# A change to a kernel

A Trainium2 kernel in Tile for eight cores. Each change is traced through the code before it is run; then its result is given, and at the end why.

## The inputs

From the reference program:

~~~python
D_MODEL = 1024
BATCH = 1
SEQ = 2048
DEPTH = 1
D_MIX = D_MODEL
D_CONV = D_MIX // 2
CONV_HEADS = 8
CONV_WIDTH = 3
D_POOL = D_MIX - D_CONV
POOL_WINDOWS = (2, 4, 8, 16)
N_POOL_GROUPS = len(POOL_WINDOWS)
D_POOL_GROUP = D_POOL // N_POOL_GROUPS
D_IN_PROJ = 3 * D_CONV + D_POOL
N_EXPERT_GROUPS = 4
EXPERTS_PER_GROUP = 8
N_EXPERTS = N_EXPERT_GROUPS * EXPERTS_PER_GROUP
TOP_K = 2
D_EXPERT = D_MODEL // 2
EXPERT_BLOCK = 128
D_PLE = 256
DEEPNORM_ALPHA = (2 * DEPTH) ** 0.25
DEEPNORM_BETA = (8 * DEPTH) ** -0.25
LN_EPS = 1e-5
kernel_name = "hybrid_conv_pool_hmoe_encoder"
_drawn_inputs = setup_float32
def setup_float32(seed: int = 0) -> dict:
    key = jax.random.key(0)
    ks = jax.random.split(key, 32)
    L, D = DEPTH, D_MODEL
    def nrm(k, shape, scale):
        return jax.random.normal(k, shape, jnp.float32) * scale
    return {
        "x": nrm(ks[0], (BATCH, SEQ, D), 1.0),
        "p": nrm(ks[1], (DEPTH, BATCH, SEQ, D_PLE), 1.0),
        "ln0_g": 1.0 + nrm(ks[2], (D,), 0.02),
        "ln0_b": nrm(ks[3], (D,), 0.02),
        "w_in": nrm(ks[4], (L, D, D_IN_PROJ), D ** -0.5),
        "b_in": nrm(ks[5], (L, D_IN_PROJ), 0.02),
        "conv_w": nrm(ks[6], (L, CONV_WIDTH, D_CONV), CONV_WIDTH ** -0.5),
        "pool_w": nrm(ks[7], (L, N_POOL_GROUPS, D_POOL_GROUP, D_POOL_GROUP), D_POOL_GROUP ** -0.5),
        "pool_scale": 1.0 + nrm(ks[8], (L, D_POOL), 0.02),
        "w_o": nrm(ks[9], (L, D_MIX, D), DEEPNORM_BETA * D_MIX ** -0.5),
        "ln1_g": 1.0 + nrm(ks[10], (L, D), 0.02),
        "ln1_b": nrm(ks[11], (L, D), 0.02),
        "w_router_group": nrm(ks[12], (L, D, N_EXPERT_GROUPS), D ** -0.5),
        "b_router_group": nrm(ks[13], (L, N_EXPERT_GROUPS), 0.01),
        "w_router_expert": nrm(ks[14], (L, N_EXPERT_GROUPS, D, EXPERTS_PER_GROUP), D ** -0.5),
        "b_router_expert": nrm(ks[15], (L, N_EXPERT_GROUPS, EXPERTS_PER_GROUP), 0.01),
        "w1": nrm(ks[16], (L, N_EXPERTS, D, D_EXPERT), D ** -0.5),
        "w3": nrm(ks[17], (L, N_EXPERTS, D, D_EXPERT), D ** -0.5),
        "w2": nrm(ks[18], (L, N_EXPERTS, D_EXPERT, D), DEEPNORM_BETA * D_EXPERT ** -0.5),
        "w_ple_gate": nrm(ks[19], (L, D, D), D ** -0.5),
        "b_ple_gate": nrm(ks[20], (L, D), 0.02),
        "w_ple_proj": nrm(ks[21], (L, D_PLE, D), DEEPNORM_BETA * D_PLE ** -0.5),
        "ln2_g": 1.0 + nrm(ks[22], (L, D), 0.02),
        "ln2_b": nrm(ks[23], (L, D), 0.02),
    }
def setup_float32(seed=0):
    import zlib
    import numpy as np
    out = dict(_drawn_inputs(seed))
    spreads = {}
    factors = {'b_in': 14.907,
     'pool_scale': 16.711,
     'b_router_group': 26.774,
     'b_router_expert': 21.541,
     'b_ple_gate': 29.364,
     'ln2_g': 22.755,
     'ln2_b': 23.357,
     'ln0_b': 4.147}
    for name, (base, spread) in spreads.items():
        noise = np.random.default_rng([zlib.crc32(name.encode()), seed]).standard_normal(out[name].shape)
        drawn = base * np.exp(spread * noise) if base else spread * noise
        out[name] = __import__('jax').numpy.asarray(drawn.astype(out[name].dtype))
    for name, factor in factors.items():
        out[name] = (out[name] * factor).astype(out[name].dtype)
    return out
def setup_inputs():
    return {k: jnp.asarray(v).astype(jnp.bfloat16) for k, v in setup_float32(0).items()}
~~~

## The kernel

This version passes the check below. Parts that the changes do not touch are left out, as marked.

~~~python
import numpy as np
import concourse.bass as bass
import concourse.tile as tile
from concourse import mybir
from concourse.libnrt import PhysicalAddress
from concourse.replica_groups import get_dma_mask_from_physical, logical_to_physical_core_id
from concourse.kernels.custom_comms.mesh import tile_mesh_allgather_device, tile_mesh_alltoall_device
F32 = mybir.dt.float32
BF = mybir.dt.bfloat16
I32 = mybir.dt.int32
U32 = mybir.dt.uint32
F16 = mybir.dt.float16
OP = mybir.AluOpType
ACT = mybir.ActivationFunctionType
AX = mybir.AxisListType
ALPHA = float(2 ** 0.25)
EPS = 1e-5
RG = [list(range(8))]
WINDOWS = (2, 4, 8, 16)
def input_shard_spec():
    return {"p": (None, None, ("core_a", "core_b", "hbm"), None)}
def _tables():
# ... lines 23 to 25 left out
    off = 0
    def put(name, a):
        nonlocal off
        a = np.asarray(a, np.float32)
        parts.append(a)
        cols[name] = (off, off + a.shape[1])
        off += a.shape[1]
# ... lines 33 to 52 left out
    return np.concatenate(parts, axis=1).astype(np.float32), cols, core, sel
def kernel(tc, ins, outs):
    nc = tc.nc
    V, S, G, T = nc.vector, nc.scalar, nc.gpsimd, nc.tensor
# ... lines 57 to 64 left out
    with es:
        cp = es.enter_context(tc.tile_pool(name="const", bufs=1))
        wp = es.enter_context(tc.tile_pool(name="wts", bufs=13))
        xr = es.enter_context(tc.tile_pool(name="xr", bufs=1))
        sb = es.enter_context(tc.tile_pool(name="sb", bufs=2))
        sm = es.enter_context(tc.tile_pool(name="small", bufs=2))
        dp = es.enter_context(tc.tile_pool(name="dram", bufs=1, space=bass.MemoryType.DRAM))
        pp = es.enter_context(tc.tile_pool(name="psum", bufs=6, space=bass.MemoryType.PSUM))
        pc = es.enter_context(tc.tile_pool(name="psumc", bufs=2, space=bass.MemoryType.PSUM))
        chain = ("fp_", "tp1", "lg", "mt", "mp", "rk", "ip", "tpp")
        def bank(shape, dt, name):
            return (pc if name in chain else pp).tile(shape, dt, name=name, tag="b")
        x = ins["x"]
        xt = [cp.tile([128, 1024], BF, name=f"x{h}", tag="xs", bufs=2) for h in range(2)]
        xh = sb.tile([128, 1024], BF, name="xh", tag="t2", bufs=3)
        ct = cp.tile([128, tab.shape[1]], F32, name="ct")
        x0d = nc.sync.dma_start(out=xt[0][:], in_=x[0, bass.ds(pid * 256, 128), :])
        nc.scalar.dma_start(out=xh[0:8, :], in_=x[0, bass.ds((pid * 256 + 2040) % 2048, 8), :])
        nc.scalar.dma_start(out=xh[8:16, :], in_=x[0, bass.ds((pid * 256 + 256) % 2048, 8), :])
        x1d = nc.sync.dma_start(out=xt[1][:], in_=x[0, bass.ds(pid * 256 + 128, 128), :])
        nc.sync.dma_start(out=ct[:], in_=tab_d[:, :])
        def C(name):
            a, b = cols[name]
            return ct[:, a:b]
        stg = cp.tile([48, 128], BF, name="stg")
        r0 = 0
        for src in (ins["ln0_g"][:], ins["ln0_b"][:], ins["b_in"][0, :], ins["pool_scale"][0, :]):
# ... lines 92 to 95 left out
        fv = cp.tile([128, 48], F32, name="fv")
        g0T, b0T, binT, pscT = fv[:, 0:8], fv[:, 8:16], fv[:, 16:32], fv[:, 32:36]
        cwf = fv[:, 36:48].rearrange("p (j c) -> p j c", c=4)
        def rowvec(name, src, n=1024, eng=G, **kw):
            t_ = cp.tile([128, n], BF, name=name, **kw)
            eng.dma_start(out=t_[:], in_=src.unsqueeze(0).broadcast_to([128, n]))
            return t_
        paced = [x0d, x1d]
        def after(i, j, why):
            tc.add_manual_dep(i.ins, j.ins.name, mybir.DependencyInfo(mybir.DependencyClass.Sync, mybir.DependencyReason.DATA), reason=why)
        def behind(i, j):
            tc.add_manual_dep(i.ins, j.ins.name, mybir.DependencyInfo(mybir.DependencyClass.NoSync, mybir.DependencyReason.DATA), reason="order")
        gate = []
        def w_dma(dst, src):
            nk = src.shape[1]
            for q in range(2):
                ks = slice(q * nk // 2, (q + 1) * nk // 2)
                i = nc.sync.dma_start(out=dst[:, ks, :], in_=src[:, ks, :])
                if gate:
                    after(i, gate.pop(), "gate weights")
                if len(paced) >= 3:
                    after(i, paced[-3], "pace weights")
                paced.append(i)
        def load_w(src, name):
            t_ = wp.tile([128, 4096], BF, name=name, tag="w")
            w_dma(t_[:].rearrange("p (a n) -> p a n", n=src.shape[-1]), src)
            return t_
        win = {}
        for u in (3, 0, 2, 1):
            win[u] = load_w(ins["w_in"][0, :, u * 512:(u + 1) * 512].rearrange("(k p) n -> p k n", p=128), f"win{u}")
        crt = cp.tile([128, 66], F32, name="crt")
        G.dma_start(out=crt[:], in_=core_d[bass.ds(pid, 1), :].broadcast_to([128, 66]))
        pw = cp.tile([128, 4, 128], BF, name="pw")
        G.dma_start(out=pw[:], in_=ins["pool_w"][0].rearrange("g c d -> c g d"))
        wo = [load_w(ins["w_o"][0, u * 512:(u + 1) * 512, :].rearrange("(k p) n -> p k n", p=128), f"wo{u}") for u in range(2)]
        g0R = rowvec("g0R", ins["ln0_g"][:], tag="gb", bufs=2)
        b0R = rowvec("b0R", ins["ln0_b"][:], tag="gb", bufs=2)
        g1R = rowvec("g1R", ins["ln1_g"][0, :], eng=nc.sync)
        b1R = rowvec("b1R", ins["ln1_b"][0, :], eng=nc.sync)
        wrb = cp.tile([128, 8, 36], BF, name="wrb")
# ... lines 136 to 138 left out
        wr = cp.tile([128, 8, 36], F32, name="wr")
        G.tensor_copy(out=wr[:], in_=wrb[:])
        brb = cp.tile([128, 36], BF, name="brb")
        nc.sync.dma_start(out=brb[:, 0:4], in_=ins["b_router_group"][0:1, :].broadcast_to([128, 4]))
        nc.sync.dma_start(out=brb[:, 4:36], in_=ins["b_router_expert"][0].rearrange("g e -> (g e)").unsqueeze(0).broadcast_to([128, 32]))
        br = cp.tile([128, 36], F32, name="br")
        G.tensor_copy(out=br[:], in_=brb[:])
        bgr = cp.tile([1, 1024], BF, name="bgr")
        nc.sync.dma_start(out=bgr[:], in_=ins["b_ple_gate"][0:1, :])
        wpg = [load_w(ins["w_ple_gate"][0, u * 512:(u + 1) * 512, :].rearrange("(k p) n -> p k n", p=128), f"wpg{u}") for u in range(2)]
        wppt = wp.tile([128, 4096], BF, name="wpp", tag="w")
        wpp = wppt[:, 0:2048].rearrange("p (k n) -> p k n", n=1024)
        w_dma(wpp, ins["w_ple_proj"][0].rearrange("(k p) n -> p k n", p=128))
        pt = cp.tile([128, 2, 256], BF, name="pt")
        nc.sync.dma_start(out=pt[:], in_=ins["p"][0, 0].rearrange("(h p) c -> p h c", p=128))
        self_ = cp.tile([32, 4], F32, name="self")
        G.dma_start(out=self_[:], in_=sel_d[bass.ds(pid, 1), :, :].rearrange("o e g -> (o e) g"))
        selb = cp.tile([32, 4], BF, name="selb")
        G.tensor_copy(out=selb[:], in_=self_[:])
        XD = [dp.tile([1024, 1024], BF, name=f"X{h}") for h in range(2)]
        ew = {}
        et = {}
        def load_e(g, j):
            e = pid + g * 8
            src = ins[("w1", "w3", "w2")[j]][0, bass.ds(e, 1), :, :].rearrange("o (k p) n -> p (o k) n", p=128)
            et[g, j] = load_w(src, f"e{g}{j}")
            ew[g, j] = et[g, j][:].rearrange("p (k n) -> p k n", n=(512, 512, 1024)[j])
        for g, j in ((0, 0), (0, 1), (0, 2), (1, 0)):
            load_e(g, j)
        identb = cp.tile([128, 128], BF, name="identb")
        S.copy(out=identb[:], in_=C("ident"))
        ltrib = cp.tile([128, 128], BF, name="ltrib")
        G.tensor_copy(out=ltrib[:], in_=C("ltri"))
        onesb = cp.tile([128, 128], BF, name="onesb")
        G.memset(onesb[:], 1.0)
        def ln_mv(src, mv, n=128):
            st = sm.tile([128, 2, 6], F32, name="st")
            for i in range(2):
                V.bn_stats(out=st[:n, i, :], in_=src[:n, i * 512:(i + 1) * 512])
            V.bn_aggr(out=mv, in_=st[:n, :, :])
        def rsqrt(var, n):
            ve = sm.tile([128, 2, n], F32, name="ve")
            V.tensor_scalar(out=ve[:, 0, :], in0=var, scalar1=EPS, scalar2=None, op0=OP.add)
            it = sm.tile([128, n], I32, name="it")
            V.tensor_scalar(out=it[:], in0=ve[:, 0, :].bitcast(I32), scalar1=1, scalar2=None, op0=OP.logical_shift_right)
            rs = sm.tile([128, n], F32, name="rs")
            V.tensor_scalar(out=rs[:].bitcast(I32), in0=it[:], scalar1=-1.0, scalar2=float(0x5F1FFFF9), op0=OP.mult, op1=OP.add)
            V.tensor_scalar(out=ve[:, 1, :], in0=ve[:, 0, :], scalar1=-0.703952253, scalar2=None, op0=OP.mult)
            V.tensor_scalar(out=ve[:, 0, :], in0=ve[:, 0, :], scalar1=-0.5, scalar2=None, op0=OP.mult)
            nt = sm.tile([128, n], F32, name="nt")
            for j, c in ((1, 0.703952253 * 2.38924456), (0, 1.5)):
                if n == 1:
                    V.tensor_scalar(out=nt[:], in0=rs[:], scalar1=rs[:, 0:1], scalar2=ve[:, j, 0:1], op0=OP.mult, op1=OP.mult)
                else:
                    V.tensor_tensor(out=nt[:], in0=rs[:], in1=rs[:], op=OP.mult)
                    V.tensor_tensor(out=nt[:], in0=nt[:], in1=ve[:, j, :], op=OP.mult)
                V.scalar_tensor_tensor(out=rs[:], in0=nt[:], scalar=c, in1=rs[:], op0=OP.add, op1=OP.mult)
            return rs
        x0Tt = xr.tile([128, 4096], BF, name="x0T", tag="sB")
        x0T = x0Tt[:, 0:2176].rearrange("p (k n) -> p k n", n=272)
        mv3 = cp.tile([128, 3, 2], F32, name="mv3")
        V.memset(mv3[:], 1.0)
        for i, (src, n) in enumerate(((xt[0], 128), (xh, 16), (xt[1], 128))):
            ln_mv(src, mv3[:n, i, :], n)
        rs3 = rsqrt(mv3[:, :, 1], 3)
        fp_ = bank([128, 48], BF, "fp_")
        T.transpose(fp_[:], stg[:], identb[:48, :48])
        V.tensor_copy(out=fv[:], in_=fp_[:])
        nb = sm.tile([128, 1], F32, name="nb")
        V.scalar_tensor_tensor(out=nb[:], in0=mv3[:, 2, 0:1], scalar=-1.0, in1=rs3[:, 2:3], op0=OP.mult, op1=OP.mult)
        for i, (src, n) in enumerate(((xt[0], 128), (xh, 16), (xt[1], 128))):
            xn = sb.tile([128, 1024], BF, name="xn", tag="t2", bufs=3)
# ... lines 211 to 232 left out
        def resid(h):
            i = 2 * h
            a = cp.tile([128, 1024], F32, name=f"ax0_{h}")
            i_ = V.scalar_tensor_tensor(out=a[:], in0=xt[h][:], scalar=mv3[:, i, 0:1], in1=g0R[:], op0=OP.subtract, op1=OP.mult)
            behind(i_, last_ev)
            V.scalar_tensor_tensor(out=a[:], in0=a[:], scalar=rs3[:, i:i + 1], in1=b0R[:], op0=OP.mult, op1=OP.add)
            ax0.append(a)
        yTt = xr.tile([128, 4096], BF, name="yT", tag="sA")
        yT = yTt[:, 0:2048].rearrange("p (h k n) -> p h k n", h=2, k=8)
        def zmm(dst, u, c, xs):
            w = win[u][:].rearrange("p (k n) -> p k n", n=512)
            for k in range(8):
                T.matmul(dst, lhsT=w[:, k, c * 128:(c + 1) * 128], rhs=xs[:, k, :], start=(k == 0), stop=(k == 7))
        def mixer(h):
            xs = x0T[:, :, h * 128:h * 128 + 144]
            msk = crt[:, 64 + h:65 + h]
            e0 = 0 if h == 0 else 136
            u4 = sb.tile([128, 4, 144], F32, name="u4", bufs=1)
            for q in range(2):
                up = bank([128, 2, 144], F32, "up")
                for c in range(2):
                    zmm(up[:, c, :], 3, 2 * q + c, xs)
                for c in range(2):
                    S.activation(out=u4[:, 2 * q + c, :], in_=up[:, c, :], func=ACT.Identity, bias=binT[:, 12 + 2 * q + c:13 + 2 * q + c], scale=1.0)
            V.tensor_scalar(out=u4[:, :, e0:e0 + 8], in0=u4[:, :, e0:e0 + 8], scalar1=msk, scalar2=None, op0=OP.mult)
            hh = sb.tile([128, 4, 144], F32, name="hh", bufs=1)
            v = sb.tile([128, 4, 144], F32, name="v", bufs=1)
            y = sb.tile([128, 4, 128], F32, name="y", bufs=1)
            for c in range(4):
                    p_ = bank([128, 3, 144], F32, "pz")
                    for j, u in ((0, 0), (1, 2), (2, 1)):
                        zmm(p_[:, j, :], u, c, xs)
                    S.activation(out=hh[:, c, :], in_=p_[:, 0, :], func=ACT.Identity, bias=binT[:, c:c + 1], scale=1.0)
                    V.scalar_tensor_tensor(out=v[:, c, :], in0=p_[:, 1, :], scalar=binT[:, 8 + c:9 + c], in1=hh[:, c, :], op0=OP.add, op1=OP.mult)
                    V.tensor_scalar(out=v[:, c, e0:e0 + 8], in0=v[:, c, e0:e0 + 8], scalar1=msk, scalar2=None, op0=OP.mult)
                    S.activation(out=y[:, c, :], in_=v[:, c, 7:135], func=ACT.Copy, scale=cwf[:, 0, c:c + 1])
                    V.scalar_tensor_tensor(out=y[:, c, :], in0=v[:, c, 8:136], scalar=cwf[:, 1, c:c + 1], in1=y[:, c, :], op0=OP.mult, op1=OP.add)
                    V.scalar_tensor_tensor(out=y[:, c, :], in0=v[:, c, 9:137], scalar=cwf[:, 2, c:c + 1], in1=y[:, c, :], op0=OP.mult, op1=OP.add)
                    V.scalar_tensor_tensor(out=yT[:, h, c, :], in0=p_[:, 2, 8:136], scalar=binT[:, 4 + c:5 + c], in1=y[:, c, :], op0=OP.add, op1=OP.mult)
            cur, n = u4, 144
            pd = sb.tile([128, 4, 128], BF, name="pd", bufs=1)
            zp = bank([128, 4, 128], F32, "zp")
            te = 0 if h == 0 else 120
            for c, w in enumerate(WINDOWS):
                st_ = w // 2
                n2 = n - st_
                nx = sb.tile([128, 4 - c, n2], F32, name=f"s{w}", bufs=1)
                src = cur[:, :, :] if c == 0 else cur[:, 1:, :]
                V.tensor_tensor(out=nx[:], in0=src[:, :, :n2], in1=src[:, :, st_:st_ + n2], op=OP.add)
                cur, n = nx, n2
                of = 8 - w // 2
                er = crt[:, h * 32 + c * 8:h * 32 + c * 8 + 8]
                V.tensor_tensor(out=nx[:, 0, of + te:of + te + 8], in0=nx[:, 0, of + te:of + te + 8], in1=er, op=OP.mult)
                V.scalar_tensor_tensor(out=pd[:, c, :], in0=nx[:, 0, of:of + 128], scalar=1.0 / w, in1=u4[:, c, 8:136], op0=OP.mult, op1=OP.subtract)
                T.matmul(zp[:, c, :], lhsT=pw[:, c, :], rhs=pd[:, c, :], start=True, stop=True)
            V.tensor_tensor(out=yT[:, h, 4:8, :], in0=zp[:], in1=pscT.unsqueeze(2).broadcast_to([128, 4, 128]), op=OP.mult)
        def route(h):
            mp = bank([128, 8, 4], F32, "mp")
            for r in range(8):
                T.matmul(mp[:, r, :], lhsT=mall[h][:, r, :], rhs=selb[:], start=True, stop=True)
            M = sm.tile([128, 32], F32, name="M")
            V.tensor_copy(out=M[:].rearrange("p (g r) -> p r g", g=4), in_=mp[:])
            Mb = sm.tile([128, 32], BF, name="Mb")
            V.tensor_copy(out=Mb[:], in_=M[:])
            inc = sm.tile([128, 32], F32, name="inc")
            V.tensor_tensor_scan(out=inc[:], data0=C("rmask"), data1=M[:], initial=0.0, op0=OP.mult, op1=OP.add)
            exc = sm.tile([128, 32], BF, name="exc")
            V.tensor_tensor(out=exc[:], in0=inc[:], in1=M[:], op=OP.subtract)
            rk = bank([128, 32], F32, "rk")
            T.matmul(rk[:], lhsT=ltrib[:], rhs=Mb[:], start=True, stop=False)
            T.matmul(rk[:], lhsT=onesb[:], rhs=exc[:], start=False, stop=True)
            mr = sm.tile([128, 32], F32, name="mr")
            V.tensor_tensor(out=mr[:], in0=M[:], in1=rk[:], op=OP.mult)
            rv = sm.tile([128, 8], F32, name="rv")
            V.tensor_reduce(out=rv[:], in_=mr[:].rearrange("p (g r) -> p r g", g=4), axis=AX.X, op=OP.add)
            B = sm.tile([128, 8, 4], F16, name="B")
            V.tensor_tensor(out=B[:], in0=M[:].rearrange("p (g r) -> p r g", g=4), in1=C("vals").unsqueeze(2).broadcast_to([128, 8, 4]), op=OP.mult)
            A = sb.tile([128, 8, 128], F16, name="A", tag="ad", bufs=1)
            V.tensor_tensor(out=A[:], in0=rv[:].unsqueeze(2).broadcast_to([128, 8, 128]), in1=C("iota").unsqueeze(1).broadcast_to([128, 8, 128]), op=OP.is_equal)
            ip = bank([128, 4], F32, "ip")
            for r in range(8):
                T.matmul(ip[:], lhsT=A[:, r, :], rhs=B[:, r, :], start=(r == 0), stop=(r == 7))
            idx = cp.tile([128, 4], I32, name=f"idx{h}")
            V.tensor_scalar(out=idx[:], in0=ip[:], scalar1=-1.0, scalar2=None, op0=OP.add)
            xgt = xr.tile([128, 4096], BF, name=f"xg{h}", tag=("sA", "sB")[h])
            xgt_.append(xgt)
            xg = xgt[:, 0:4096].rearrange("p (g n) -> p g n", n=1024)
            G.memset(xg, 0.0)
            for g in range(4):
                gi_ = G.indirect_dma_start(out=xg[:, g, :], out_offset=None, in_=XD[h][:, :], in_offset=bass.IndirectOffsetOnAxis(ap=idx[:, g:g + 1].bitcast(U32), axis=0), bounds_check=1023, oob_is_err=False)
                if h == 0 and g == 0:
                    gate.append(gi_)
            return xg, idx
        def up_phase(h, g):
            xg, idx = routed[h]
            w1, w3 = ew[g, 0], ew[g, 1]
            xT = sb.tile([128, 8, 128], BF, name="xT", tag="t2", bufs=3)
            for q in range(2):
                xp = bank([128, 4, 128], BF, "xp")
                for k in range(4):
                    T.transpose(xp[:, k, :], xg[:, g, (4 * q + k) * 128:(4 * q + k + 1) * 128], identb[:])
                if q == 0:
                    S.copy(out=xT[:, 0:4, :], in_=xp[:])
                else:
                    V.tensor_copy(out=xT[:, 4:8, :], in_=xp[:])
            hp = [bank([128, 4, 128], F32, "hp") for _ in range(2)]
            for j, w in ((0, w1), (1, w3)):
                for m in range(4):
                    for k in range(8):
                        T.matmul(hp[j][:, m, :], lhsT=w[:, k, m * 128:(m + 1) * 128], rhs=xT[:, k, :], start=(k == 0), stop=(k == 7))
            sl = sb.tile([128, 512], F32, name="sl", tag="sl")
            S.activation(out=sl[:], in_=hp[0][:].rearrange("p m n -> p (m n)"), func=ACT.Silu)
            hT = sb.tile([128, 4, 128], BF, name="hT")
            V.tensor_tensor(out=hT[:].rearrange("p m n -> p (m n)"), in0=sl[:], in1=hp[1][:].rearrange("p m n -> p (m n)"), op=OP.mult)
            return hT
        def down_phase(h, g, hT):
            xg, idx = routed[h]
            w2 = ew[g, 2]
            ys = sb.tile([128, 1024], BF, name="ys", tag="ys", bufs=3)
            for n in range(2):
                yp = bank([128, 512], F32, "yp")
                for m in range(4):
                    T.matmul(yp[:], lhsT=hT[:, m, :], rhs=w2[:, m, n * 512:(n + 1) * 512], start=(m == 0), stop=(m == 3))
                if n == 0:
                    S.copy(out=ys[:, 0:512], in_=yp[:])
                else:
                    V.tensor_copy(out=ys[:, 512:1024], in_=yp[:])
            G.indirect_dma_start(out=XD[h][:, :], out_offset=bass.IndirectOffsetOnAxis(ap=idx[:, g:g + 1].bitcast(U32), axis=0), in_=ys[:], in_offset=None, bounds_check=1023, oob_is_err=False)
        def ple(h):
            for n in range(2):
                ns = slice(n * 512, (n + 1) * 512)
                gt = bank([128, 512], F32, "gt")
                pj = bank([128, 512], F32, "pj")
                for k in range(8):
                    w = wpg[k // 4][:].rearrange("p (k n) -> p k n", n=1024)
                    T.matmul(gt[:], lhsT=x1Tb[h][:, k, :], rhs=w[:, k % 4, ns], start=(k == 0), stop=False)
                T.matmul(gt[:], lhsT=onesb[0:1, :], rhs=bgr[0:1, ns], start=False, stop=True)
                for k in range(2):
                    T.matmul(pj[:], lhsT=pT[:, k, h * 128:(h + 1) * 128], rhs=wpp[:, k, ns], start=(k == 0), stop=(k == 1))
                sg = sb.tile([128, 512], F32, name="sg", tag="sl")
                S.activation(out=sg[:], in_=gt[:], func=ACT.Tanh, scale=0.5)
                G.tensor_scalar(out=sg[:], in0=sg[:], scalar1=0.5, scalar2=0.5, op0=OP.mult, op1=OP.add)
                V.tensor_tensor(out=sg[:], in0=sg[:], in1=pj[:], op=OP.mult)
                V.scalar_tensor_tensor(out=base[h][:, ns], in0=base[h][:, ns], scalar=ALPHA, in1=sg[:], op0=OP.mult, op1=OP.add)
        def ship_back(h):
            rc = spare[h]
            with tc.collective(replica_groups=RG, shared_outs=rc, sems=2, stream=f"r{h}") as cc:
                for n in range(2):
                    inc = cc.remote_dma_broadcast_einops(rc[n], XD[h][:, n * 512:(n + 1) * 512], remote_sem=cc.sems[n], rearrange="R (S t) f -> S t R f", sizes={"t": 128})
                    cc.wait_inc(cc.sems[n], inc, acquire=[rc[n]])
            return rc
        def combine(h, rc):
            dg = sb.tile([128, 8, 128], BF, name="dg", tag="ad", bufs=1)
            for c in range(8):
                V.tensor_scalar(out=dg[:, c, :], in0=identb[:], scalar1=gate8[h][:, c:c + 1], scalar2=None, op0=OP.mult)
            t2 = base[h]
            st = sm.tile([128, 2, 6], F32, name="st")
            for n in range(2):
                ns = slice(n * 512, (n + 1) * 512)
                fp = bank([128, 512], F32, "fp")
                for c in range(8):
                    i_ = T.matmul(fp[:], lhsT=dg[:, c, :], rhs=rc[n][:, c, :], start=(c == 0), stop=(c == 7))
                if h == 1:
                    stores[0](n, i_)
                V.tensor_tensor(out=t2[:, ns], in0=t2[:, ns], in1=fp[:], op=OP.add)
                V.bn_stats(out=st[:, n, :], in_=t2[:, ns])
            mv = sm.tile([128, 2], F32, name="mv")
            V.bn_aggr(out=mv[:], in_=st[:])
            rs = rsqrt(mv[:, 1:2], 1)
            ot = sb.tile([128, 1024], BF, name="ot", tag="ys", bufs=3)
            oa = spare[2 + h]
            with tc.collective(replica_groups=RG, shared_outs=oa, sems=2, stream=f"o{h}") as cc:
                for n in range(2):
                    ns = slice(n * 512, (n + 1) * 512)
                    V.scalar_tensor_tensor(out=t2[:, ns], in0=t2[:, ns], scalar=mv[:, 0:1], in1=g2R[:, ns], op0=OP.subtract, op1=OP.mult)
                    V.scalar_tensor_tensor(out=ot[:, ns], in0=t2[:, ns], scalar=rs[:, 0:1], in1=b2R[:, ns], op0=OP.mult, op1=OP.add)
                for arm in tc.SwitchCoreId([mybir.EngineType.Pool]):
                    r = arm.logical % 8
                    t = logical_to_physical_core_id(arm.logical - r, arm.node_id_4)
                    to = PhysicalAddress.from_phys(t)
                    for n in range(2):
                        cc.remote_dma(oa[n][:, r, :], ot[:, n * 512:(n + 1) * 512], remote_sem=cc.sems[n], pid=to.pnc, routing_id=to.rid, dma_engine_mask=get_dma_mask_from_physical(arm.pa.phys, t))
                    if r == 0:
                        total = sum(get_dma_mask_from_physical(logical_to_physical_core_id(arm.logical + q, arm.node_id_4), t).bit_count() for q in range(8))
                        for n in range(2):
                            cc.wait_inc(cc.sems[n], total, acquire=[oa[n]])
            def store(n, dep=None):
                i = nc.sync.dma_start(out=out[0].rearrange("(r b t) f -> t r b f", r=8, b=2)[:, :, h, n * 512:(n + 1) * 512], in_=oa[n])
                if dep is not None:
                    after(i, dep, "store behind the exchange")
            if h == 0:
                stores.append(store)
            else:
                for n in range(2):
                    store(n)
# ... lines 428 to 430 left out
        routed = []
# ... lines 432 to 434 left out
        for h in range(2):
            mixer(h)
            resid(h)
            if h == 0:
                pT = cp.tile([128, 2, 256], BF, name="pT")
                for hh_ in range(2):
                    tp = bank([128, 2, 128], BF, "tpe")
                    for k in range(2):
                        T.transpose(tp[:, k, :], pt[:, hh_, k * 128:(k + 1) * 128], identb[:])
                    S.copy(out=pT[:, :, hh_ * 128:(hh_ + 1) * 128], in_=tp[:])
            if h == 1:
                routed.append(route(0))
                for g, j in ((2, 1), (2, 2), (3, 0), (3, 1), (3, 2)):
                    load_e(g, j)
                g2R = rowvec("g2R", ins["ln2_g"][0, :], eng=nc.sync)
                b2R = rowvec("b2R", ins["ln2_b"][0, :], eng=nc.sync)
            t1 = ax0[h]
            for n in range(2):
                mx = bank([128, 512], F32, "mx")
                for k in range(8):
                    w = wo[k // 4][:].rearrange("p (k n) -> p k n", n=1024)
                    T.matmul(mx[:], lhsT=yT[:, h, k, :], rhs=w[:, k % 4, n * 512:(n + 1) * 512], start=(k == 0), stop=(k == 7))
                V.scalar_tensor_tensor(out=t1[:, n * 512:(n + 1) * 512], in0=ax0[h][:, n * 512:(n + 1) * 512], scalar=ALPHA, in1=mx[:], op0=OP.mult, op1=OP.add)
            mv = sm.tile([128, 2], F32, name="mv")
            ln_mv(t1, mv[:])
# ... lines 460 to 463 left out
            sd = cp.tile([128, 1024], BF, name=f"send{h}", tag="xs", bufs=2)
            sdi = S.copy(out=sd[:], in_=x1[:])
            tile_mesh_allgather_device(tc, XD[h][:, :].rearrange("(r p) f -> r p f", p=128), sd[:], "R p f -> S R p f", replica_groups=RG, stream=f"x{h}")
            if h == 0:
                gate.append(sdi)
                for g, j in ((1, 1), (1, 2), (2, 0)):
                    load_e(g, j)
            base.append(x1)
            x1f = sb.tile([128, 8, 128], F32, name="x1f", tag="f4", bufs=1)
            xb = cp.tile([128, 8, 128], BF, name=f"x1T{h}")
            for q in range(2):
                tp = bank([128, 4, 128], F32, "tp1")
                for k in range(4):
                    T.transpose(tp[:, k, :], x1[:, (4 * q + k) * 128:(4 * q + k + 1) * 128], C("ident"))
                if q == 0:
                    S.copy(out=x1f[:, 0:4, :], in_=tp[:])
                    S.copy(out=xb[:, 0:4, :], in_=tp[:])
                else:
# ... lines 482 to 486 left out
            L = sm.tile([128, 44], F32, name="L")
            V.memset(L[:, 36:44], -1e30)
            V.tensor_tensor(out=L[:, 0:36], in0=lg[:], in1=br[:], op=OP.add)
            gp = sm.tile([128, 8], F32, name="gp")
            V.memset(gp[:, 4:8], -1e30)
            V.tensor_copy(out=gp[:, 0:4], in_=L[:, 0:4])
            g8 = sm.tile([128, 8], F32, name="g8")
            V.max(out=g8[:], in_=gp[:])
            gi = sm.tile([128, 8], U32, name="gi")
            V.max_index(out=gi[:], in_max=g8[:], in_values=gp[:])
            gif = sm.tile([128, 1], F32, name="gif")
            V.tensor_copy(out=gif[:], in_=gi[:, 0:1])
            th = sm.tile([128, 4], F32, name="th")
            V.tensor_scalar(out=th[:], in0=L[:, 0:4], scalar1=g8[:, 0:1], scalar2=0.5, op0=OP.subtract, op1=OP.mult)
            S.activation(out=th[:], in_=th[:], func=ACT.Tanh)
            den = sm.tile([128, 4], F32, name="den")
# ... lines 503 to 505 left out
            gw = sm.tile([128, 1], F32, name="gw")
            V.tensor_reduce(out=gw[:], in_=den[:], axis=AX.X, op=OP.add)
            V.reciprocal(out=gw[:], in_=gw[:])
            pen = sm.tile([128, 4], F32, name="pen")
            V.tensor_scalar(out=pen[:], in0=C("iota")[:, 0:4], scalar1=gif[:, 0:1], scalar2=None, op0=OP.is_equal)
            V.tensor_scalar(out=pen[:], in0=pen[:], scalar1=1e30, scalar2=-1e30, op0=OP.mult, op1=OP.add)
            me = sm.tile([128, 32], F32, name="me")
            V.tensor_tensor(out=me[:].rearrange("p (g e) -> p g e", e=8), in0=L[:, 4:36].rearrange("p (g e) -> p g e", e=8), in1=pen[:].unsqueeze(2).broadcast_to([128, 4, 8]), op=OP.add)
            e8 = sm.tile([128, 8], F32, name="e8")
            V.max(out=e8[:], in_=me[:])
            ei = sm.tile([128, 8], U32, name="ei")
            V.max_index(out=ei[:], in_max=e8[:], in_values=me[:])
            eif = sm.tile([128, 2], F32, name="eif")
            V.tensor_copy(out=eif[:], in_=ei[:, 0:2])
            oh = sm.tile([128, 2, 32], F32, name="oh")
            for j in range(2):
                V.tensor_scalar(out=oh[:, j, :], in0=C("iota")[:, 0:32], scalar1=eif[:, j:j + 1], scalar2=None, op0=OP.is_equal)
            msk = sm.tile([128, 32], BF, name="msk")
# ... lines 524 to 526 left out
            ms = cp.tile([32, 128], BF, name=f"ms{h}")
            V.tensor_copy(out=ms[:], in_=mt[:])
            ma = cp.tile([32, 8, 128], BF, name=f"mall{h}")
# ... lines 530 to 532 left out
            dd = sm.tile([128, 1], F32, name="dd")
            V.tensor_tensor(out=dd[:], in0=e8[:, 0:1], in1=e8[:, 1:2], op=OP.subtract)
            S.activation(out=dd[:], in_=dd[:], func=ACT.Tanh, scale=0.5)
            ww = sm.tile([128, 2], F32, name="ww")
# ... lines 537 to 539 left out
            gg = sm.tile([128, 32], F32, name="gg")
            V.tensor_scalar(out=gg[:], in0=oh[:, 0, :], scalar1=ww[:, 0:1], scalar2=None, op0=OP.mult)
            V.scalar_tensor_tensor(out=gg[:], in0=oh[:, 1, :], scalar=ww[:, 1:2], in1=gg[:], op0=OP.mult, op1=OP.add)
            g8c = cp.tile([128, 8], F32, name=f"g8c{h}")
            V.tensor_reduce(out=g8c[:], in_=gg[:].rearrange("p (g c) -> p c g", c=8), axis=AX.X, op=OP.add)
            gate8.append(g8c)
        ple(0)
        ple(1)
        routed.append(route(1))
        spare = [[t_[:].rearrange("p (r f) -> p r f", f=512) for t_ in q] for q in
                 ((wppt, xgt_[0]), (et[1, 0], et[1, 1]), (et[0, 0], et[0, 1]), (et[1, 2], et[2, 0]))]
        pend = None
        rcs = {}
        for h, g in [(h, g) for h in range(2) for g in range(4)]:
            hT = up_phase(h, g)
            if pend:
                down_phase(*pend)
                if pend[:2] == (0, 3):
                    rcs[0] = ship_back(0)
                if pend[:2] == (1, 0):
                    combine(0, rcs[0])
            pend = (h, g, hT)
        down_phase(*pend)
        combine(1, ship_back(1))
~~~

## The check

Each version is built for the chip and then run in the instruction-level simulator with its race detector on. The run must end, and the outputs must be finite and agree with the reference within bounds. A version can fail by a data race, a semaphore race, a deadlock, NaN or inf, wrong values, a read of memory that it has not written, or a refusal by the build. The simulator fills memory that was never written with NaN and refuses most reads of bytes that still belong to an earlier tile. Tile gives a tile its slot at its first write; tiles of one tag take their slots in the order in which the code first writes them, while other ready work may be reordered; a deadlock over slots is found when the kernel is built.

## Change 1, to the kernel above

~~~diff
--- before.py
+++ after.py
@@ -71,7 +71,7 @@
         dp = es.enter_context(tc.tile_pool(name="dram", bufs=1, space=bass.MemoryType.DRAM))
         pp = es.enter_context(tc.tile_pool(name="psum", bufs=6, space=bass.MemoryType.PSUM))
         pc = es.enter_context(tc.tile_pool(name="psumc", bufs=2, space=bass.MemoryType.PSUM))
-        chain = ("fp_", "tp1", "lg", "mt", "mp", "rk", "ip", "tpp")
+        chain = ("fp_", "tp1", "lg", "mt", "mp", "rk", "ip", "ipo")
         def bank(shape, dt, name):
             return (pc if name in chain else pp).tile(shape, dt, name=name, tag="b")
         x = ins["x"]
@@ -123,6 +123,8 @@
         win = {}
         for u in (3, 0, 2, 1):
             win[u] = load_w(ins["w_in"][0, :, u * 512:(u + 1) * 512].rearrange("(k p) n -> p k n", p=128), f"win{u}")
+        pt = cp.tile([128, 2, 256], BF, name="pt")
+        nc.sync.dma_start(out=pt[:], in_=ins["p"][0, 0].rearrange("(h p) c -> p h c", p=128))
         crt = cp.tile([128, 66], F32, name="crt")
         G.dma_start(out=crt[:], in_=core_d[bass.ds(pid, 1), :].broadcast_to([128, 66]))
         pw = cp.tile([128, 4, 128], BF, name="pw")
@@ -149,8 +151,6 @@
         wppt = wp.tile([128, 4096], BF, name="wpp", tag="w")
         wpp = wppt[:, 0:2048].rearrange("p (k n) -> p k n", n=1024)
         w_dma(wpp, ins["w_ple_proj"][0].rearrange("(k p) n -> p k n", p=128))
-        pt = cp.tile([128, 2, 256], BF, name="pt")
-        nc.sync.dma_start(out=pt[:], in_=ins["p"][0, 0].rearrange("(h p) c -> p h c", p=128))
         self_ = cp.tile([32, 4], F32, name="self")
         G.dma_start(out=self_[:], in_=sel_d[bass.ds(pid, 1), :, :].rearrange("o e g -> (o e) g"))
         selb = cp.tile([32, 4], BF, name="selb")
@@ -171,6 +171,8 @@
         G.tensor_copy(out=ltrib[:], in_=C("ltri"))
         onesb = cp.tile([128, 128], BF, name="onesb")
         G.memset(onesb[:], 1.0)
+        onesf = cp.tile([128, 4], F32, name="onesf")
+        G.memset(onesf[:], 1.0)
         def ln_mv(src, mv, n=128):
             st = sm.tile([128, 2, 6], F32, name="st")
             for i in range(2):
@@ -247,7 +249,9 @@
             xs = x0T[:, :, h * 128:h * 128 + 144]
             msk = crt[:, 64 + h:65 + h]
             e0 = 0 if h == 0 else 136
-            u4 = sb.tile([128, 4, 144], F32, name="u4", bufs=1)
+            ra = sb.tile([128, 2304], BF, name="ra", tag="xT")[:].bitcast(F32)
+            rb = sb.tile([128, 2304], BF, name="rb", tag="xT")[:].bitcast(F32)
+            u4 = ra[:, 0:576].rearrange("p (c n) -> p c n", n=144)
             for q in range(2):
                 up = bank([128, 2, 144], F32, "up")
                 for c in range(2):
@@ -255,9 +259,9 @@
                 for c in range(2):
                     S.activation(out=u4[:, 2 * q + c, :], in_=up[:, c, :], func=ACT.Identity, bias=binT[:, 12 + 2 * q + c:13 + 2 * q + c], scale=1.0)
             V.tensor_scalar(out=u4[:, :, e0:e0 + 8], in0=u4[:, :, e0:e0 + 8], scalar1=msk, scalar2=None, op0=OP.mult)
-            hh = sb.tile([128, 4, 144], F32, name="hh", bufs=1)
-            v = sb.tile([128, 4, 144], F32, name="v", bufs=1)
-            y = sb.tile([128, 4, 128], F32, name="y", bufs=1)
+            hh = ra[:, 576:1152].rearrange("p (c n) -> p c n", n=144)
+            v = rb[:, 0:576].rearrange("p (c n) -> p c n", n=144)
+            y = rb[:, 576:1088].rearrange("p (c n) -> p c n", n=128)
             for c in range(4):
                     p_ = bank([128, 3, 144], F32, "pz")
                     for j, u in ((0, 0), (1, 2), (2, 1)):
@@ -273,10 +277,11 @@
             pd = sb.tile([128, 4, 128], BF, name="pd", bufs=1)
             zp = bank([128, 4, 128], F32, "zp")
             te = 0 if h == 0 else 120
+            rc_ = sb.tile([128, 1024], F32, name="rc", tag="f4", bufs=1)
             for c, w in enumerate(WINDOWS):
                 st_ = w // 2
                 n2 = n - st_
-                nx = sb.tile([128, 4 - c, n2], F32, name=f"s{w}", bufs=1)
+                nx = (rc_[:, 0:4 * n2] if c == 0 else rc_[:, 572:572 + 3 * n2]).rearrange("p (c n) -> p c n", n=n2) if c < 2 else sb.tile([128, 4 - c, n2], F32, name=f"s{w}", bufs=1)
                 src = cur[:, :, :] if c == 0 else cur[:, 1:, :]
                 V.tensor_tensor(out=nx[:], in0=src[:, :, :n2], in1=src[:, :, st_:st_ + n2], op=OP.add)
                 cur, n = nx, n2
@@ -298,22 +303,62 @@
             V.tensor_tensor_scan(out=inc[:], data0=C("rmask"), data1=M[:], initial=0.0, op0=OP.mult, op1=OP.add)
             exc = sm.tile([128, 32], BF, name="exc")
             V.tensor_tensor(out=exc[:], in0=inc[:], in1=M[:], op=OP.subtract)
-            rk = bank([128, 32], F32, "rk")
-            T.matmul(rk[:], lhsT=ltrib[:], rhs=Mb[:], start=True, stop=False)
-            T.matmul(rk[:], lhsT=onesb[:], rhs=exc[:], start=False, stop=True)
+            rkt = bank([128, 2, 32], F32, "rk")
+            rk = rkt[:, 0, :]
+            T.matmul(rkt[:, 1, :], lhsT=onesb[:], rhs=Mb[:], start=True, stop=True)
+            T.matmul(rk, lhsT=ltrib[:], rhs=Mb[:], start=True, stop=False)
+            T.matmul(rk, lhsT=onesb[:], rhs=exc[:], start=False, stop=True)
             mr = sm.tile([128, 32], F32, name="mr")
-            V.tensor_tensor(out=mr[:], in0=M[:], in1=rk[:], op=OP.mult)
+            V.tensor_tensor(out=mr[:], in0=M[:], in1=rk, op=OP.mult)
             rv = sm.tile([128, 8], F32, name="rv")
             V.tensor_reduce(out=rv[:], in_=mr[:].rearrange("p (g r) -> p r g", g=4), axis=AX.X, op=OP.add)
             B = sm.tile([128, 8, 4], F16, name="B")
             V.tensor_tensor(out=B[:], in0=M[:].rearrange("p (g r) -> p r g", g=4), in1=C("vals").unsqueeze(2).broadcast_to([128, 8, 4]), op=OP.mult)
-            A = sb.tile([128, 8, 128], F16, name="A", tag="ad", bufs=1)
+            A = sb.tile([128, 8, 128], F16, name="A", tag="ad", bufs=2)
             V.tensor_tensor(out=A[:], in0=rv[:].unsqueeze(2).broadcast_to([128, 8, 128]), in1=C("iota").unsqueeze(1).broadcast_to([128, 8, 128]), op=OP.is_equal)
             ip = bank([128, 4], F32, "ip")
             for r in range(8):
                 T.matmul(ip[:], lhsT=A[:, r, :], rhs=B[:, r, :], start=(r == 0), stop=(r == 7))
             idx = cp.tile([128, 4], I32, name=f"idx{h}")
             V.tensor_scalar(out=idx[:], in0=ip[:], scalar1=-1.0, scalar2=None, op0=OP.add)
+            n4 = sm.tile([128, 4], F32, name="n4")
+            V.tensor_reduce(out=n4[:], in_=rkt[:, 1, :].rearrange("p (g r) -> p g r", g=4), axis=AX.X, op=OP.add)
+            o4 = sm.tile([128, 4], F32, name="o4")
+            V.tensor_scalar(out=o4[:], in0=n4[:], scalar1=-128.0, scalar2=0.0, op0=OP.add, op1=OP.max)
+            oc = sm.tile([128, 4], F32, name="oc")
+            V.tensor_tensor_scan(out=oc[:], data0=onesf[:], data1=o4[:], initial=0.0, op0=OP.mult, op1=OP.add)
+            os_ = sm.tile([128, 4], F32, name="os")
+            V.scalar_tensor_tensor(out=os_[:], in0=oc[:], scalar=-128.0, in1=o4[:], op0=OP.add, op1=OP.subtract)
+            mo = sm.tile([128, 32], F32, name="mo")
+            V.tensor_tensor(out=mo[:].rearrange("p (g r) -> p g r", g=4), in0=rk.rearrange("p (g r) -> p g r", g=4), in1=os_[:].unsqueeze(2).broadcast_to([128, 4, 8]), op=OP.add)
+            V.tensor_tensor(out=mo[:], in0=mo[:], in1=M[:], op=OP.mult)
+            ro = sm.tile([128, 8], F32, name="ro")
+            V.tensor_reduce(out=ro[:], in_=mo[:].rearrange("p (g r) -> p r g", g=4), axis=AX.X, op=OP.add)
+            BO = sm.tile([128, 8, 5], F16, name="BO")
+            V.scalar_tensor_tensor(out=BO[:, :, 0:4], in0=mr[:].rearrange("p (g r) -> p r g", g=4), scalar=128.0, in1=B[:], op0=OP.is_ge, op1=OP.mult)
+            bs = sm.tile([128, 8], F32, name="bs")
+            V.tensor_reduce(out=bs[:], in_=BO[:, :, 0:4], axis=AX.X, op=OP.add)
+            V.tensor_copy(out=BO[:, :, 4], in_=bs[:])
+            AO = sb.tile([128, 8, 128], F16, name="AO", tag="ad", bufs=2)
+            V.tensor_tensor(out=AO[:], in0=ro[:].unsqueeze(2).broadcast_to([128, 8, 128]), in1=C("iota").unsqueeze(1).broadcast_to([128, 8, 128]), op=OP.is_equal)
+            ipo = bank([128, 5], F32, "ipo")
+            for r in range(8):
+                T.matmul(ipo[:], lhsT=AO[:, r, :], rhs=BO[:, r, :], start=(r == 0), stop=(r == 7))
+            idxo = cp.tile([128, 5], I32, name=f"idxo{h}")
+            V.tensor_scalar(out=idxo[:], in0=ipo[:], scalar1=-1.0, scalar2=None, op0=OP.add)
+            fl = sm.tile([128, 4], F32, name="fl")
+            V.tensor_scalar(out=fl[:], in0=o4[:], scalar1=1.0, scalar2=None, op0=OP.min)
+            wd = sm.tile([128, 8], F32, name="wd")
+            V.tensor_scalar(out=wd[:, 0:4], in0=fl[:], scalar1=oc[:, 3:4], scalar2=128.0, op0=OP.mult, op1=OP.min)
+            V.tensor_scalar(out=wd[:, 4:8], in0=fl[:], scalar1=510.0, scalar2=2.0, op0=OP.mult, op1=OP.add)
+            V.tensor_scalar(out=n4[:], in0=n4[:], scalar1=128.0, scalar2=2.0, op0=OP.min, op1=OP.max)
+            V.tensor_tensor(out=wd[:, 0:4], in0=wd[:, 0:4], in1=n4[:], op=OP.add)
+            wi = cp.tile([128, 8], I32, name=f"wi{h}")
+            V.tensor_copy(out=wi[:], in_=wd[:])
+            ms_ = []
+            for q in range(2):
+                rg = [T.value_load(wi[0:1, 4 * q + g:4 * q + g + 1], min_val=1, max_val=(256, 512)[q]) for g in range(4)]
+                ms_.append(T.move_shape([T.shape_register(h * 8 + q * 4 + g) for g in range(4)], [[(1, r_)] for r_ in rg]))
             xgt = xr.tile([128, 4096], BF, name=f"xg{h}", tag=("sA", "sB")[h])
             xgt_.append(xgt)
             xg = xgt[:, 0:4096].rearrange("p (g n) -> p g n", n=1024)
@@ -322,42 +367,62 @@
                 gi_ = G.indirect_dma_start(out=xg[:, g, :], out_offset=None, in_=XD[h][:, :], in_offset=bass.IndirectOffsetOnAxis(ap=idx[:, g:g + 1].bitcast(U32), axis=0), bounds_check=1023, oob_is_err=False)
                 if h == 0 and g == 0:
                     gate.append(gi_)
-            return xg, idx
-        def up_phase(h, g):
-            xg, idx = routed[h]
-            w1, w3 = ew[g, 0], ew[g, 1]
-            xT = sb.tile([128, 8, 128], BF, name="xT", tag="t2", bufs=3)
+            xgo = sb.tile([128, 1024], BF, name="xgo", tag="t2", bufs=3)
+            G.memset(xgo[:], 0.0)
+            G.indirect_dma_start(out=xgo[:], out_offset=None, in_=XD[h][:, :], in_offset=bass.IndirectOffsetOnAxis(ap=idxo[:, 4:5].bitcast(U32), axis=0), bounds_check=1023, oob_is_err=False)
+            return xg, idx, idxo, xgo, ms_
+        def dyn(h, q, g, dst, w, mv, **kw):
+            sr = T.shape_register(h * 8 + q * 4 + g)
+            i = T.matmul(dst.shape_from_register(sr), lhsT=w, rhs=mv.shape_from_register(sr), **kw)
+            behind(i, routed[h][4][q])
+        def turn(src, dst):
             for q in range(2):
                 xp = bank([128, 4, 128], BF, "xp")
                 for k in range(4):
-                    T.transpose(xp[:, k, :], xg[:, g, (4 * q + k) * 128:(4 * q + k + 1) * 128], identb[:])
+                    T.transpose(xp[:, k, :], src[:, (4 * q + k) * 128:(4 * q + k + 1) * 128], identb[:])
                 if q == 0:
-                    S.copy(out=xT[:, 0:4, :], in_=xp[:])
+                    S.copy(out=dst[:, 0:4, :], in_=xp[:])
                 else:
-                    V.tensor_copy(out=xT[:, 4:8, :], in_=xp[:])
-            hp = [bank([128, 4, 128], F32, "hp") for _ in range(2)]
-            for j, w in ((0, w1), (1, w3)):
-                for m in range(4):
-                    for k in range(8):
-                        T.matmul(hp[j][:, m, :], lhsT=w[:, k, m * 128:(m + 1) * 128], rhs=xT[:, k, :], start=(k == 0), stop=(k == 7))
-            sl = sb.tile([128, 512], F32, name="sl", tag="sl")
-            S.activation(out=sl[:], in_=hp[0][:].rearrange("p m n -> p (m n)"), func=ACT.Silu)
-            hT = sb.tile([128, 4, 128], BF, name="hT")
-            V.tensor_tensor(out=hT[:].rearrange("p m n -> p (m n)"), in0=sl[:], in1=hp[1][:].rearrange("p m n -> p (m n)"), op=OP.mult)
+                    V.tensor_copy(out=dst[:, 4:8, :], in_=xp[:])
+        def turn_shared(h):
+            xTo = sb.tile([128, 1024], BF, name="xTo", tag="t2", bufs=3)
+            turn(routed[h][3], xTo[:].rearrange("p (k n) -> p k n", n=128))
+            return xTo[:].rearrange("p (k n) -> p k n", n=128)
+        def up_phase(h, g):
+            xg = routed[h][0]
+            w1, w3 = ew[g, 0], ew[g, 1]
+            xT = sb.tile([128, 2304], BF, name="xT", tag="xT")[:, 0:2048].rearrange("p (k n) -> p k n", n=256)
+            turn(xg[:, g, :], xT[:, :, 0:128])
+            S.copy(out=xT[:, :, 128:256], in_=shared[h])
+            hT = sb.tile([128, 4, 256], BF, name="hT")
+            for q in range(2):
+                hp = [bank([128, 2, 256], F32, "hp") for _ in range(2)]
+                for j, w in ((0, w1), (1, w3)):
+                    for m in range(2):
+                        for k in range(8):
+                            dyn(h, 0, g, hp[j][:, m, :], w[:, k, (2 * q + m) * 128:(2 * q + m + 1) * 128], xT[:, k, :], start=(k == 0), stop=(k == 7))
+                sl = sb.tile([128, 512], F32, name="sl", tag="sl")
+                S.activation(out=sl[:], in_=hp[0][:].rearrange("p m n -> p (m n)"), func=ACT.Silu)
+                V.tensor_tensor(out=hT[:, 2 * q:2 * q + 2, :].rearrange("p m n -> p (m n)"), in0=sl[:], in1=hp[1][:].rearrange("p m n -> p (m n)"), op=OP.mult)
             return hT
         def down_phase(h, g, hT):
-            xg, idx = routed[h]
+            xg, idx, idxo = routed[h][:3]
             w2 = ew[g, 2]
-            ys = sb.tile([128, 1024], BF, name="ys", tag="ys", bufs=3)
-            for n in range(2):
-                yp = bank([128, 512], F32, "yp")
-                for m in range(4):
-                    T.matmul(yp[:], lhsT=hT[:, m, :], rhs=w2[:, m, n * 512:(n + 1) * 512], start=(m == 0), stop=(m == 3))
-                if n == 0:
-                    S.copy(out=ys[:, 0:512], in_=yp[:])
-                else:
-                    V.tensor_copy(out=ys[:, 512:1024], in_=yp[:])
-            G.indirect_dma_start(out=XD[h][:, :], out_offset=bass.IndirectOffsetOnAxis(ap=idx[:, g:g + 1].bitcast(U32), axis=0), in_=ys[:], in_offset=None, bounds_check=1023, oob_is_err=False)
+            for b in range(2):
+                ys = sb.tile([128, 1024], BF, name="ys", tag="ys", bufs=4)
+                for n in range(2):
+                    yp = bank([128, 512], F32, "yp")
+                    for m in range(4):
+                        if b == 0:
+                            T.matmul(yp[:], lhsT=hT[:, m, 0:128], rhs=w2[:, m, n * 512:(n + 1) * 512], start=(m == 0), stop=(m == 3))
+                        else:
+                            dyn(h, 1, g, yp[:], hT[:, m, 128:256], w2[:, m, n * 512:(n + 1) * 512], start=(m == 0), stop=(m == 3))
+                    if n + b == 1:
+                        V.tensor_copy(out=ys[:, n * 512:(n + 1) * 512], in_=yp[:])
+                    else:
+                        S.copy(out=ys[:, n * 512:(n + 1) * 512], in_=yp[:])
+                ix = idx if b == 0 else idxo
+                G.indirect_dma_start(out=XD[h][:, :], out_offset=bass.IndirectOffsetOnAxis(ap=ix[:, g:g + 1].bitcast(U32), axis=0), in_=ys[:], in_offset=None, bounds_check=1023, oob_is_err=False)
         def ple(h):
             for n in range(2):
                 ns = slice(n * 512, (n + 1) * 512)
@@ -382,7 +447,7 @@
                     cc.wait_inc(cc.sems[n], inc, acquire=[rc[n]])
             return rc
         def combine(h, rc):
-            dg = sb.tile([128, 8, 128], BF, name="dg", tag="ad", bufs=1)
+            dg = sb.tile([128, 8, 128], BF, name="dg", tag="ad", bufs=2)
             for c in range(8):
                 V.tensor_scalar(out=dg[:, c, :], in0=identb[:], scalar1=gate8[h][:, c:c + 1], scalar2=None, op0=OP.mult)
             t2 = base[h]
@@ -399,7 +464,7 @@
             mv = sm.tile([128, 2], F32, name="mv")
             V.bn_aggr(out=mv[:], in_=st[:])
             rs = rsqrt(mv[:, 1:2], 1)
-            ot = sb.tile([128, 1024], BF, name="ot", tag="ys", bufs=3)
+            ot = sb.tile([128, 1024], BF, name="ot", tag="ys", bufs=4)
             oa = spare[2 + h]
             with tc.collective(replica_groups=RG, shared_outs=oa, sems=2, stream=f"o{h}") as cc:
                 for n in range(2):
@@ -446,8 +511,8 @@
                 routed.append(route(0))
                 for g, j in ((2, 1), (2, 2), (3, 0), (3, 1), (3, 2)):
                     load_e(g, j)
-                g2R = rowvec("g2R", ins["ln2_g"][0, :], eng=nc.sync)
-                b2R = rowvec("b2R", ins["ln2_b"][0, :], eng=nc.sync)
+                g2R = rowvec("g2R", ins["ln2_g"][0, :], eng=nc.sync, tag="gb", bufs=2)
+                b2R = rowvec("b2R", ins["ln2_b"][0, :], eng=nc.sync, tag="gb", bufs=2)
             t1 = ax0[h]
             for n in range(2):
                 mx = bank([128, 512], F32, "mx")
@@ -469,7 +534,7 @@
                 for g, j in ((1, 1), (1, 2), (2, 0)):
                     load_e(g, j)
             base.append(x1)
-            x1f = sb.tile([128, 8, 128], F32, name="x1f", tag="f4", bufs=1)
+            x1f = sb.tile([128, 1024], F32, name="x1f", tag="f4", bufs=1)[:].rearrange("p (k n) -> p k n", n=128)
             xb = cp.tile([128, 8, 128], BF, name=f"x1T{h}")
             for q in range(2):
                 tp = bank([128, 4, 128], F32, "tp1")
@@ -548,9 +613,12 @@
         routed.append(route(1))
         spare = [[t_[:].rearrange("p (r f) -> p r f", f=512) for t_ in q] for q in
                  ((wppt, xgt_[0]), (et[1, 0], et[1, 1]), (et[0, 0], et[0, 1]), (et[1, 2], et[2, 0]))]
+        shared = {}
         pend = None
         rcs = {}
         for h, g in [(h, g) for h in range(2) for g in range(4)]:
+            if g == 0:
+                shared[h] = turn_shared(h)
             hT = up_phase(h, g)
             if pend:
                 down_phase(*pend)
~~~

### Trace

1. The diff, hunk by hunk.
 - `chain`: "tpp" leaves and "ipo" joins the two-bank pool `pc`.
 - The `pt` load moves up on the sync queue.
 - `onesf` [128,4] F32 is new and is memset by G.
 - mixer: u4/hh become views of `ra`, and v/y views of `rb` (tag "xT", 2 slots of 4608 B). s2/s4 become views of `rc` (tag "f4").
 - route: `rk` becomes one slice of `rkt` [128,2,32]. Counts, overflow index `idxo`, widths `wi`, PE shape registers and `xgo` are added.
 - up/down: token blocks widen to 256, matmuls take register shapes, and there is a second scatter.
 - Tag "ad" goes to 2 slots and "ys" to 4; g2R/b2R move to tag "gb".
 - `x1f` takes a flat form, and `shared` is new.

2. The mixer views. `ra` has 1152 floats: u4 takes 0..575 and hh 576..1151. `rb` has v at 0..575 and y at 576..1087, inside 1152. For rc, c=0 has n2=143, so 4*143=572 floats; c=1 has n2=141, so 572+423=995, inside 1024. Input and output of the c=1 add are disjoint. At c=2, n2=137 and a separate tile holds the result. Every read element is written by the same producers as before.

3. Does "f4" with one slot deadlock? First writes run rc(mixer 0), x1f(0), rc(mixer 1), x1f(1). The last reader of each comes before the next first write: s4 is read by the c=2 add, and x1f by the router lines of its own iteration (partly left out). No cycle shows.

4. Tag "xT", two slots: ra, rb, ra, rb, then eight xT tiles. Mixer 1's ra waits only for mixer 0's reads. xT of step i waits for the up matmuls of step i-2, which come earlier in PE order. That closes.

5. Tag "t2", three slots. Among the printed lines xh and three xn come first, then xgo(0), xgo(1), xTo(0), xTo(1). xTo(1) needs xgo(0)'s slot, whose only reader is `turn_shared(0)`, before any up phase. `shared[0]` still has its own slot while h=0 runs. No cycle.

6. "gb": g0R and b0R are last read by `resid(1)`, which precedes the g2R/b2R loads in code, so those loads wait for those reads. The `pt` move only puts its unchanged write earlier than its readers in `T.transpose(tp[:, k, :], pt[...])`.

7. Space per partition. Removed: u4, hh, v at 2304 each, y 2048, s2 2288, s4 1692, g2R/b2R 4096, together 17036 B. Added: xT 9216, hT 2048, ad 2048, ys 2048, together 15360 B, plus about 1 KiB of small tiles. The total does not grow materially.

8. PSUM in route. `rkt[:, 1, :]` is a finished single matmul before `rk` starts. The Trainium skill's PSUM page says a start flag clears bits over the bank and not data, so the counts stay readable, and `rk`'s second matmul adds onto set bits. With two slots, ipo needs one that rkt or ip frees, and rkt's readers (mr, n4, mo) all precede ipo's matmuls, whose AO and BO are computed from them. Each V instruction here has one PSUM input. Closed.

9. Index arithmetic. With zero-based ranks (`iota` is compared with `gif` as a zero-based value; `_tables` is partly left out), a group of 140 has o4=12, and os is the prior overflow minus 128. Rank 128 maps to prior overflow + 0, so ro is the right shared column. BO keeps only ranks >=128. Column 4 of BO sums the groups, so `idxo[:,4]` gathers all shared rows. Unused rows become -1, which as U32 exceeds `bounds_check=1023` and is skipped. The sound part is the addressing.

10. Widths. For n4=60: o4=0, fl=0, wd[g]=0+60=60, wd[4+g]=2. For n4=140 with total overflow 12: wd[g]=12+128=140, wd[4+g]=512. For n4=0: 2 and 2. All fit max 256 and 512. Shape registers 0..15 are distinct, and `behind(i, routed[h][4][q])` orders use after the move on the same engine.

11. What do the register-shaped matmuls leave unwritten? `dyn` uses `dst.shape_from_register(sr)`, so for n4=60 `hp[j][:, m, :]` receives columns 0..59 of 256, for m=0 and m=1. Then `S.activation(out=sl[:], in_=hp[0][:].rearrange("p m n -> p (m n)"), func=ACT.Silu)` reads all 512 columns. Does anything write columns 60..255 under this tile? No memset of hp exists, and the only writers are these matmuls. The skill's rule that a start flag clears bits, not data, means those bytes keep what the bank held.

12. What do they hold? Pool `pp` has six banks under tag "b", used earlier by up, pz, zp, mx, gt and pj. So the bytes beyond column 59 belong to an earlier tile, or carry the NaN fill if never written. V's `in1=hp[1][:]` reads the same unwritten range.

13. Could the counts cover 256 columns in every group? That needs each of four groups per core to have at least 128 rows and overflow totalling 128. A half has 1024 tokens with top-2, so 2048 picks over 32 experts, an average of 64 per expert. Across eight cores most groups stay below 128, so the partial read is certain.

14. The down phase, b=1: for a group without overflow the width is 2, so `yp` gets columns 0..1 of 512. Then `V.tensor_copy(out=ys[:, n * 512:(n + 1) * 512], in_=yp[:])` or the S copy reads all 512. 510 columns were never written by this tile. In block b=0, `hT[:, m, 0:128]` carries the garbage tokens as lhsT columns, which affect only their own output rows, and those are skipped by index. So the final values could stay right on a chip, yet the reads themselves are of another tile's data.

15. Second users of the widened blocks: ys with four slots, two per down phase, each released by its scatter. The two scatters of one g go to disjoint rows (rank below 128 against the rest). No order problem appears.

16. Weighing: slots, space, indices and registers close. The first certain fault is the Silu read of hp in `up_phase(0, 0)`, columns beyond the register width, repeated in yp. It meets the refusal of stale or unwritten bytes before any output exists. The open point is how register-shaped writes are accounted: if they counted at the full static shape the version would run through. NaN carried onward is the lesser alternative. Forecast: a read of data that this tile never wrote.

Verdict before the run: it reads memory that it has not written, or goes out of bounds (chance of passing: 36 in 100).

### Result

The version read memory that it had not written, or went out of bounds.

~~~text
concourse.bass_interp.WorkerFailure: Worker process crashed during simulation: 1 (exit code 1), 2 (exit code 1), 3 (exit code 1), 4 (exit code 1), 5 (exit code 1), 6 (exit code 1), 7 (exit code 1), 8 (exit code 1)
Worker 1 raised RuntimeError: Attempt to read data for psum tensor hp_1469 (id: 56) accessed memory that's potentially conflicting with
- gt_1246 (line 76, id: 46)
(The other workers' errors are in this exception's `raised`, and on stderr.)
~~~

## Trying a fix

Steps 11 and 12 found it: `hp_1469` (id 56) is the tile whose columns past the register width Silu and the product read, and `gt_1246` (line 76, id 46) is the bank's earlier `ple` tile. Step 14's `yp` has the same gap. Both need defined bytes before `dyn` writes.

~~~diff
--- before.py
+++ after.py
@@ -398,4 +398,6 @@
             for q in range(2):
                 hp = [bank([128, 2, 256], F32, "hp") for _ in range(2)]
+                for j in range(2):
+                    V.memset(hp[j][:], 0.0)
                 for j, w in ((0, w1), (1, w3)):
                     for m in range(2):
@@ -413,4 +415,6 @@
                 for n in range(2):
                     yp = bank([128, 512], F32, "yp")
+                    if b == 1:
+                        V.memset(yp[:], 0.0)
                     for m in range(4):
                         if b == 0:
~~~

Each memset covers its whole 2 KiB bank before the first matmul, so the full-width reads find zeros beyond the register width; a start flag clears bits, not these zeros, and overwrites the live columns. No tile or slot is added, and Vector's order stays code order. The remaining risk is a fault that the stopped run hid: the overflow total exceeding 128, the second scatter, or the reuse of buffers in the exchanges. That leaves a pass likelier than not. Chance of passing: 77 in 100.

The patched version passed the check.

The run confirms that zeroing both tiles removes the refused reads, and that no further fault shows in the simulator; the patched version was not run on a chip. The patch cures the fault and keeps every register width. It adds 48 memsets on Vector, each ordered before the matmuls into its tile. By the code they change no row that is scattered: they give defined bytes to columns whose results the index drops. The forecast's "Vector's order stays code order" is too strong: first writes of one tag are held to it, while independent ready work may be reordered. So is "Both need defined bytes before `dyn` writes": the bytes have to be defined before they are read, and narrower reads would need none past the register width. The `yp` hunk was not tested alone.

## Why change 1 failed

`dyn` writes only the columns that the register counts, while the instructions that empty the bank read the full static tile. What decides is the check's own rule: most reads of bytes that still belong to an earlier tile are refused, and these are among them.

The version was not run on a chip. By the code only the checker objects. Stale columns reach only the matching rows of `ys`, or for width 2 a block whose group has no overflow. Those rows have index -1, which `bounds_check=1023` skips. In the earlier kernel full-width matmuls protected these reads.

The trace in hindsight. Steps 11 and 12 decided it and hold. Step 13's certainty holds on a recount: covering 256 columns everywhere needs 8 × (512 + 128) = 5120 picks, but a half has 2048. Step 14's second gap, `yp` with width 2, is real in the failing version, though the printed message does not show it; the patched version zeroes that tile for `b == 1`. The first result settles step 16's doubt: register-shaped writes do not count at full static shape. Step 9's zero-based ranks rest partly on the left-out `_tables`, and step 3 on left-out router lines.

To carry over. When matmuls get a register-set width, compare the columns written at the smallest width with the columns that the evacuating instructions read; either the reads are narrowed to the written columns, or other writes to the same tile must cover the rest before the read.
